# A change to a kernel

A Trainium2 kernel in raw Bass. Each change is traced through the code before it is run; then its result is given, and at the end why.

## The inputs

From the reference program:

~~~python
D_MODEL = 1024
BATCH = 1
SEQ = 512
DEPTH = 2
CTX_LEN = 256
GRID_W = 64
Q_BLOCK = 128
ROPE_THETA = 10000.0
EPS = 1e-6
F_GROUPS = 4
F_GROUP_DIM = 128
F_WIDTH = F_GROUPS * F_GROUP_DIM
MLA_HEADS = 8
MLA_Q_RANK = 256
MLA_KV_RANK = 256
MLA_NOPE_DIM = 64
MLA_ROPE_DIM = 32
MLA_QK_DIM = MLA_NOPE_DIM + MLA_ROPE_DIM
MLA_V_DIM = 64
MLA_WIDTH = MLA_HEADS * MLA_V_DIM
GQA_HEADS = 8
GQA_KV_HEADS = 2
GQA_GROUP = GQA_HEADS // GQA_KV_HEADS
GQA_HEAD_DIM = 64
GQA_WIDTH = GQA_HEADS * GQA_HEAD_DIM
GQA_KV_WIDTH = GQA_KV_HEADS * GQA_HEAD_DIM
N_BRANCHES = 3
D_FF = 4 * D_MODEL
N_MOD = 6
KV_COLS = MLA_KV_RANK + MLA_ROPE_DIM + 2 * GQA_KV_WIDTH
KV_SPLITS = (MLA_KV_RANK, MLA_KV_RANK + MLA_ROPE_DIM, MLA_KV_RANK + MLA_ROPE_DIM + GQA_KV_WIDTH)
REST_SPLITS = (F_WIDTH, F_WIDTH + MLA_Q_RANK, F_WIDTH + MLA_Q_RANK + GQA_WIDTH)
IN_COLS = KV_COLS + F_WIDTH + MLA_Q_RANK + GQA_WIDTH + N_BRANCHES * D_MODEL
HEAD_DIM = 64
N_A_LAYERS = DEPTH // 2
MEM_HEADS = 4
def setup_inputs(seed=0):
    out = dict(first_inputs(seed))
    for name, value in second_inputs(seed + 1).items():
        if name != "x":
            out[name + "_2"] = value
    return out
def setup_inputs(seed=0):
    import zlib
    import numpy as np
    out = dict(_drawn_inputs(seed))
    spreads = {}
    factors = {'ctx': 7.273,
     'b_ada': 4.072,
     'b_gate': 8.0,
     'mla_q_g': 8.0,
     'mla_kv_g': 8.0,
     'w_uq': 6.29,
     'w_uk': 6.879,
     'gqa_q_g': 8.0,
     'gqa_k_g': 8.0,
     'a_norm_2': 3.991,
     'a_q_norm_2': 8.0,
     'a_k_norm_2': 7.757,
     'a_lambda_q1_2': 3.689,
     'a_subln_2': 7.095,
     'kv_norm_2': 8.0,
     'b_norm_2': 8.0,
     'mem_norm_2': 8.0,
     'mem_q_norm_2': 8.0,
     'mem_k_norm_2': 8.0}
    for name, (base, spread) in spreads.items():
        noise = np.random.default_rng([zlib.crc32(name.encode()), seed]).standard_normal(out[name].shape)
        drawn = base * np.exp(spread * noise) if base else spread * noise
        out[name] = __import__('jax').numpy.asarray(drawn.astype(out[name].dtype))
    for name, factor in factors.items():
        out[name] = (out[name] * factor).astype(out[name].dtype)
    return out
~~~

## The kernel

This version passes the check below. Parts that the changes do not touch are left out, as marked.

~~~python
from collections import namedtuple
from contextlib import ExitStack, contextmanager
import itertools
from math import sqrt
import numpy as np
import concourse.bass as bass
from concourse import mybir
F32 = mybir.dt.float32
F32R = mybir.dt.float32r
I32 = mybir.dt.int32
ALU = mybir.AluOpType
ACT = mybir.ActivationFunctionType
AX_X = mybir.AxisListType.X
ds = bass.ds
P = 128
D = 1024
KD = D // P
S, M = 512, 256
T = S + M
XT, CT, NT = S // P, M // P, T // P
DEPTH = 2
# ... lines 22 to 33 left out
DFF = 4 * D
# ... lines 35 to 43 left out
MEM_W = MEM_H * HD
# ... lines 45 to 52 left out
        self.sem, self.n = sem, 0
class Chain:
    def __init__(self, sem):
        self.sem, self.base, self.k = sem, 0, 0
    def link(self, eng, ins):
        self.k += 1
        ins.then_inc(self.sem, 1)
        eng.wait_ge(self.sem, self.base + self.k)
# ... lines 61 to 78 left out
def build(nc, A, out):
    ctx = ExitStack()
    with ctx:
# ... lines 82 to 96 left out
        X = placed("X", NT, D)
        HT = placed("HT", KD, T)
        ring = [placed(f"ring{s}", SLOT) for s in range(SLOTS)]
        U = placed("U", 34128)
# ... lines 101 to 109 left out
        def view(at, *shape):
            n = int(np.prod(shape))
            v = U[:, at:at + n]
            if len(shape) == 2:
                return v.rearrange("p (a b) -> p a b", b=shape[1])
            if len(shape) == 3:
                return v.rearrange("p (a b c) -> p a b c", b=shape[1], c=shape[2])
            return v
        P1 = view(0, NT, GATE_COL)
        O = view(0, NT, D)
        MIX = view(0, KD, T)
# ... lines 121 to 126 left out
        at_att = at_ft + 8 * T
# ... lines 128 to 131 left out
        XN = view(at_xn, D)
        XN_SPARE = view(at_ft, D)
        ps = ctx.enter_context(nc.psum_tensor("ps", [P, 8, 512], F32))
# ... lines 135 to 147 left out
        xn_ready = signal("xn_ready")
# ... lines 149 to 152 left out
        turn_done = signal("turn_done")
        turn_taken = signal("turn_taken")
        hi_ready = signal("hi_ready")
        ht_ready = signal("ht_ready")
# ... lines 157 to 159 left out
        scales_ready = signal("scales_ready")
        wo_loaded = signal("wo_loaded")
# ... lines 162 to 204 left out
        dve_chain = Chain(ctx.enter_context(nc.semaphore("dve_chain")))
# ... lines 206 to 211 left out
        def slot(s, k, n, at=0):
            return ring[s][:, at:at + k * n].rearrange("p (k n) -> p k n", n=n)
        def columns(w, k, width, base=0):
# ... lines 215 to 244 left out
        def gemm(G, mms, evac, depth, split=None, join=True, ready=None, loads=None, macs=None, behind=None, between=None):
# ... lines 246 to 500 left out
            def take(self, dve, slot_index):
                u = self.unit(slot_index)
                if u is None:
                    return
                l, part, half = self.units[u]
                dve.wait_ge(mac_summed.sem, self.base + u + 1)
                if part % 3 == 2:
                    dve.wait_ge(mac_bias.sem, 32 * (self.row_base + self.rows[u + 1]))
                    dve.tensor_tensor(MAC_ROW[0:2, :], ps[0:2, self.bank, :], MAC_ROW[0:2, :], ALU.add).then_inc(mac_taken.sem, 1)
                else:
                    at = part * KD + half * 4
                    m = modc[:, l, at:at + 4, 0:self.conds]
                    sums = ps[:, self.bank, 0:8].rearrange("p (a b) -> p a b", b=2)[:, :, 0:self.conds]
                    dve.tensor_tensor(m, m, sums, ALU.add).then_inc(mac_taken.sem, 1)
# ... lines 515 to 527 left out
        MV = stat[:, 32:44].rearrange("p (t c) -> p t c", c=2)
        RSTD = stat[:, 44:50]
        SHIFT = stat[:, 122:128]
# ... lines 531 to 574 left out
        def turn_tile(pe, p, n, xn, bank):
            pe.wait_ge(xn_ready.sem, p.xn + n + 1)
            if n >= 2:
                pe.wait_ge(turn_taken.sem, p.taken + n - 1)
            for k in range(KD):
                last = pe.transpose(ps[:, bank + k // 4, k % 4 * P:(k % 4 + 1) * P], xn[:, k * P:(k + 1) * P], ident[:, :])
            last.then_inc(turn_done.sem, 1)
        def place_tile(act, p, l, part, t, bank):
            who = 0 if t < XT else 1
            tokens = slice(t * P, (t + 1) * P)
            act.wait_ge(turn_done.sem, p.turned + t + 1)
            for k in range(KD):
                last = act.activation(HT[:, k, tokens], ps[:, bank + k // 4, k % 4 * P:(k % 4 + 1) * P], ACT.Identity,
                                      scale=modc[:, l, (part + 1) * KD + k, who:who + 1],
                                      bias=modc[:, l, part * KD + k, who:who + 1])
            last.then_inc(turn_taken.sem, 1)
            act.wait_ge(turn_taken.sem, p.taken + t + 1)
            act.activation(HT_HI[:, :, tokens], HT[:, :, tokens], ACT.Copy).then_inc(hi_ready.sem, 1)
        def gain_tile(act, p, n, t, bank):
            tokens = slice(t * P, (t + 1) * P)
            act.wait_ge(turn_done.sem, p.turned + n + 1)
            for k in range(KD):
                last = act.activation(HT[:, k, tokens], ps[:, bank + k // 4, k % 4 * P:(k % 4 + 1) * P], ACT.Identity,
                                      scale=gains[:, int(t >= XT), k:k + 1])
# ... lines 599 to 681 left out
        def fourier(nt):
            groups = [(0, XT, S, 1, f) for f in range(4)] + [(XT, CT, M, S // M, f) for f in range(4) if nt > XT]
# ... lines 684 to 688 left out
            with block() as b:
# ... lines 690 to 721 left out
                def _(act):
                    def sums(i):
                        t0, n, toks, step, f = groups[i]
                        half = toks // 2
                        for trig in range(2):
# ... lines 727 to 729 left out
                            act.activation(to[:, half + 1:toks], src[:, half - 1:0:-1], ACT.Copy,
                                           scale=(1 - 2 * trig) * sqrt(step)).then_inc(evac_done.sem, 1)
# ... lines 732 to 758 left out
        def turn(dve, src, first, second, cos, sin, tmps, done=None):
# ... lines 760 to 865 left out
        def up(nt, nq):
# ... lines 867 to 869 left out
            groups = []
# ... lines 871 to 944 left out
        RX = [P1[:, 2 * i:2 * i + 2, 0:256] for i in range(2)]
        RC = [view(at_pr + 2560 + i * 256, 1, 256) for i in range(2)]
# ... lines 947 to 953 left out
        def attend(l, nq):
# ... lines 955 to 1009 left out
            with block(False) as b:
# ... lines 1011 to 1020 left out
                def _(pe):
# ... lines 1022 to 1070 left out
                    def values(g):
                        h, j = g // UH, g % UH
                        past(pe, p_split, psp_0, g + 1)
                        if j == 0:
                            past(pe, v_split, vs_0, values_at[h + 1])
                            past(pe, o_taken, o_0, h - 1)
                        if j == 6:
                            past(pe, o_taken, o_0, h)
                        va, vb, hi, lo = VA[h % 2], VB[h % 2], PH[g % PB], PL[g % PB]
                        for i in range(2 if j == 6 else 1):
                            t = XT + i if j == 6 else j
                            c = slice(i * M, (i + 1) * M) if j == 6 else slice(0, S)
                            o = ps[:, 7, 0:M] if j == 6 else ps[:, 5 + h % 2, :]
                            for n, (lhsT, rhs) in enumerate(((va, hi), (va, lo), (vb, hi))):
                                last = pe.matmul(o, lhsT[:, t, :], rhs[:, c], start=(n == 0 and t in (0, XT) and t == (XT if j == 6 else 0)),
                                                 stop=(n == 2 and t == NT - 1))
                        last.then_inc(pv_done.sem, 1)
# ... lines 1088 to 1112 left out
                def _(act):
                    def piece(h, i):
# ... lines 1115 to 1117 left out
                        for what, tiles, at in piece_parts(h, i):
                            c0, c1 = tiles[0] * P, (tiles[-1] + 1) * P
# ... lines 1120 to 1136 left out
                    def inverse_sums(h, part):
# ... lines 1138 to 1144 left out
                        act.activation(r, r, ACT.Exp, scale=-1.0).then_inc(r_ready.sem, 1)
# ... lines 1146 to 1159 left out
                def _(dve):
                    def piece_rest(h, i):
# ... lines 1162 to 1169 left out
                        for what, tiles, at in piece_parts(h, i):
                            c0, c1 = tiles[0] * P, (tiles[-1] + 1) * P
# ... lines 1172 to 1195 left out
                    def output(h, part):
                        r = h % 2 * HD
                        v, ones = slice(r, r + HD), slice(HD - r, P - r)
                        bank, rec, c0, c1 = ((5 + h % 2, RX, 0, S), (7, RC, S, T))[part]
                        past(dve, r_ready, r_0, h * (1 + ctx) + part + 1)
                        o, s, rec = in_256(ps[v, bank, 0:c1 - c0]), in_256(ps[ones, bank, 0:c1 - c0]), rec[h % 2]
                        dve_chain.link(dve, dve.tensor_tensor(s, s, rec[ones], ALU.mult))
                        dve_chain.link(dve, dve.scalar_tensor_tensor(rec[v], s, 2.0, rec[ones], ALU.subtract, ALU.mult))
                        last = dve.scalar_tensor_tensor(in_256(OT[v, h // 2, c0:c1]), o, -1.0, rec[v], ALU.mult, ALU.mult)
                        if part == ctx:
                            last.then_inc(o_taken.sem, 1)
# ... lines 1207 to 1227 left out
                def _(pool):
                    def rest(g):
# ... lines 1230 to 1235 left out
                        pool.tensor_tensor(PL[g % PB][:, :], PF[g % PB], PH[g % PB][:, :].bitcast(F32),
                                           ALU.subtract).then_inc(p_split.sem, 1)
                    def head_values(h, part):
# ... lines 1239 to 1248 left out
                        else:
                            pool.wait_ge(v_rounded.sem, vr_0 + n + 1)
                            pool.tensor_tensor(VB[p][:, :, cols], src, VA[p][:, :, cols].bitcast(F32),
                                               ALU.subtract).then_inc(v_split.sem, 1)
# ... lines 1253 to 1285 left out
        def x_again(l, nq):
            sp = nc.sync
            if l == 0:
                sp.dma_start(X[:, 0:XT, :], A["x"].rearrange("a (t p) d -> p (a t) d", p=P)).then_inc(x_back.sem, 16)
                sp.dma_start(X[:, XT:NT, :], A["ctx"].rearrange("a (t p) d -> p (a t) d", p=P)).then_inc(x_back.sem, 16)
                x_back.n += 32
            else:
                sp.dma_start(X[:, 0:XT, :], x_d).then_inc(x_back.sem, 16)
# ... lines 1294 to 1303 left out
        def gated(l, nq, macs):
            halves = [(0, 512), (512, T)] if nq == NT else [(0, 512)]
            G = 3 * len(halves)
# ... lines 1307 to 1315 left out
            def evac(b, n):
                @b.scalar
                def _(act):
                    def body(i):
                        for s in range(2):
                            for g in range(G):
                                br, (c0, c1) = g % 3, halves[g // 3]
                                act.wait_ge(mm_done.sem, i * (2 * G) + mm_done.n + s * G + g + 1)
                                act.activation(SIG[br][:, 0:c1 - c0], ps[:, 2 * br, 0:c1 - c0], ACT.Sigmoid,
                                               bias=bgate[:, g // 3, ds(i * 2 + s + br * KD, 1)]).then_inc(act_done.sem, 1)
                    loop(n, body)
                @b.vector
                def _(dve):
                    for i in range(n // 2):
                        for s in range(2):
                            for g in range(G):
                                br, (c0, c1) = g % 3, halves[g // 3]
                                dve.wait_ge(act_done.sem, i * (2 * G) + act_done.n + s * G + g + 1)
                                y, sig = ps[:, 2 * br + 1, 0:c1 - c0], SIG[br][:, 0:c1 - c0]
                                acc = ACC[:, 0:c1 - c0]
                                mix = MIX[:, ds(i * 2 + s, 1), c0:c1].rearrange("p a b -> p (a b)")
                                if br == 0:
                                    dve.wait_ge(evac_done.sem, i * (2 * G) + evac_done.n + s * G + g)
                                    dve.tensor_tensor(acc, sig, y, ALU.mult).then_inc(evac_done.sem, 1)
                                else:
                                    dve_chain.link(dve, dve.tensor_tensor(sig, sig, y, ALU.mult))
                                    dve.wait_ge(evac_done.sem, i * (2 * G) + evac_done.n + s * G + g)
                                    dve.tensor_tensor(acc if br == 1 else mix, acc, sig, ALU.add).then_inc(evac_done.sem, 1)
# ... lines 1344 to 1353 left out
            def loads(sp, free):
# ... lines 1355 to 1357 left out
                sp.wait_ge(mac_stored.sem, 16 * (macs.row_base + 2))
                for who in range(2):
                    sp.dma_start(G_ROWS[:, who, :], mod_d[l, who, 2 * D:3 * D].partition_broadcast(P)).then_inc(g_loaded.sem, 16)
                sp.dma_start(WO1, rows(A["w_o"][l])[:, :, 512:1024]).then_inc(wo_loaded.sem, 16)
# ... lines 1362 to 1364 left out
                macs.sp(sp, KD)
# ... lines 1366 to 1371 left out
            gemm(G, mms, evac, 3, (("gpsimd", "gpsimd"), 24 * P, GATE_W, 6), False, ready, loads, macs)
            act_done.n += KD * G
            return G
# ... lines 1375 to 1389 stand in the diff
            with block(False) as b:
                @b.tensor
                def _(pe):
                    for i, (t, h) in enumerate(order):
                        if i == 0:
                            pe.wait_ge(ring_full[0].sem, ring_full[0].n + 16)
# ... lines 1396 to 1417 stand in the diff
                        i = place[t, h]
                        x = X[:, t, h * 512:(h + 1) * 512]
# ... lines 1420 to 1426 stand in the diff
                    def norms(t, i):
                        dve.wait_ge(wo_taken.sem, wo_taken.n + i + 1)
                        spread(dve, p, t, EPS, 2 * t)
                        if t == 0:
# ... lines 1431 to 1446 stand in the diff
                        norms(t, residual(t, 1))
                @b.scalar
                def _(act):
                    for t in range(nq):
# ... lines 1451 to 1478 stand in the diff
                sg.n += 2 * nq
            for sg in (w_rounded[1], w_split[1]):
# ... lines 1481 to 1485 left out
        CH = 4
        CHUNKS = DFF // (CH * P)
        WN = KD * CH * P
        at_a = at_xn + D
        A_HI = [rounded_view(f"a_hi{c}", "U", at, CH, T) for c, at in enumerate((at_a, 0))]
        A_LO = [rounded_view(f"a_lo{c}", "U", at, CH, T) for c, at in enumerate((at_a + CH * T, CH * T))]
        W_HI = [rounded_view(f"w_hi{c}", "U", at, WN) for c, at in enumerate((at_a + 2 * CH * T, KD * T))]
# ... lines 1493 to 1495 left out
        z_ready, z_taken = scores_ready, o_done
        def w1_chunk(sp, l, s, c):
            sp.dma_start(slot(s, KD, CH * P), rows(A["w1"][l])[:, :, c * CH * P:(c + 1) * CH * P]).then_inc(ring_full[s].sem, 16)
        def w2_chunk(sp, l, s, c, halves=1):
            n = CH // halves
            for i in range(halves):
                first = (c * CH + i * n) * P
                sp.dma_start(slot(s, n, D, i * n * D), A["w2"][l][first:first + n * P, :].rearrange(
                    "(k p) n -> p k n", k=n)).then_inc((late_full if i else ring_full[s]).sem, 16)
# ... lines 1505 to 1518 stand in the diff
            xn = XN if more else view(32448, D)
            def half_of(i):
                return slice(i * WN // 2, (i + 1) * WN // 2)
            def weights(s, tile, n0, n1, w2):
                shape = "p (k n) -> p k n"
                width = D if w2 else CH * P
# ... lines 1525 to 1527 left out
            with block(False) as b:
                @b.sync
                def _(sp):
                    sp.wait_ge(z_ready.sem, wo_done_at)
                    w1_chunk(sp, l, W1, 1)
                    sp.wait_ge(ht_ready.sem, mix.ht + nq)
                    sp.wait_ge(mac_stored.sem, mac_stored.n)
                    for who in range(2):
                        sp.dma_start(G_ROWS[:, who, :], mod_d[l, who, 5 * D:6 * D].partition_broadcast(P)
                                     ).then_inc(g_loaded.sem, 16)
                    for i, name in enumerate(("ln2_g", "ln2_b")):
                        sp.dma_start(GB_ROWS[:, i, :], A[name][l].partition_broadcast(P)).then_inc(gb_loaded.sem, 16)
# ... lines 1540 to 1551 stand in the diff
                    small(l + 1, b)
                    b.sync(lambda sp: store_hi(sp, p))
                    @b.sync
                    def _(sp):
                        sp.dma_start(x_d, X[:, 0:XT, :]).then_inc(x_stored.sem, 16)
                @b.tensor
                def _(pe):
# ... lines 1559 to 1571 stand in the diff
                                for j, (lhsT, rhs) in enumerate(parts(hi, lo, *x)):
                                    last = pe.matmul(ps[:, g % 4, 0:c1 - c0], lhsT, rhs,
                                                     start=(k + j == 0), stop=(k == KD - 1 and j == 2))
                            last.then_inc(h_ready.sem, 1)
                    def products(z, c, s, tiles, start, stop):
# ... lines 1577 to 1579 left out
                            *weights(s, k, h * 512, (h + 1) * 512, True))]
                        for j, (lhsT, rhs) in enumerate(pairs):
# ... lines 1582 to 1601 stand in the diff
                        products(z, LAST - 1, W2, range(CH), True, False)
                    for n, t in enumerate(mem):
                        turn_tile(pe, p, n, X[:, t, :], 2 * n)
                    for half in range(2):
                        pe.wait_ge(split[W1].sem, split[W1].n + CHUNKS + half)
                        for z in range(4):
                            last = products(z, LAST, W1, range(half * CH // 2, (half + 1) * CH // 2), False, half == 1)
                            if half:
                                last.then_inc(z_ready.sem, 1)
                    for z in range(Z):
                        if z >= 4:
                            output(z, (LAST - 1) * Z, [(LAST - 1, W2), (LAST, W1)])
                        if z % 2 == 0 and z >= 4:
# ... lines 1615 to 1626 stand in the diff
                            act.wait_ge(late_full.sem, late_full.n + 16)
                        else:
                            act.wait_ge(ring_full[s].sem, ring_full[s].n + 16 * (n + 1))
                        act.activation(W_HI[s][:, w], ring[s][:, w], ACT.Copy).then_inc(rounded[s].sem, 1)
                    for c in range(CHUNKS):
                        if c == 4 and not more:
                            second_turns(act)
# ... lines 1634 to 1648 stand in the diff
                        round_(W1, LAST + half, half_of(half))
                    def placed(t):
                        if more:
                            place_tile(act, p, l + 1, 0, t, 2 * (t % 2))
# ... lines 1653 to 1656 left out
                    for t in range(nq):
# ... lines 1658 to 1661 left out
                        act.wait_ge(scales_ready.sem, scales_ready.n + t + 1)
                        if t:
                            act.wait_ge(turn_done.sem, p.turned + first + t)
                        if more:
                            act.activation(xn, X[:, t, :], ACT.Identity, scale=RSTD[:, t:t + 1],
                                           bias=SHIFT[:, t:t + 1]).then_inc(xn_ready.sem, 1)
                        else:
                            act.activation(xn, X[:, t, :], ACT.Copy, scale=RSTD[:, t:t + 1]).then_inc(xn_ready.sem, 1)
                    for t in range(nq - 2, nq):
                        placed(t)
# ... lines 1672 to 1681 stand in the diff
                    def rest(s, n, w=slice(0, WN)):
# ... lines 1683 to 1693 stand in the diff
                    for c in range(CHUNKS):
                        if c == 4 and not more:
                            second_angles(dve)
                        if c == 5:
                            for n, t in enumerate(mem):
                                spread(dve, p, t, EPS, n, True)
# ... lines 1700 to 1707 stand in the diff
                                    rest(W1, 0)
                            hidden(c, g)
                        if c == 0:
                            dve.wait_ge(g_loaded.sem, g_loaded.n + 32)
                        for z in range(Z):
                            if z == next_w1 and 0 < c < LAST:
                                rest(W1, c)
                            if 0 < c < LAST:
                                output((c - 1) * Z, z)
# ... lines 1717 to 1719 left out
                    for t in range(nq):
                        for h in range(2):
                            output((LAST - 1) * Z, 2 * t + h)
                        dve.wait_ge(z_taken.sem, z_taken.n + (LAST - 1) * Z + 2 * t + 2)
                        spread(dve, p, t, EPS, first + 2 * t)
                        gain_bias(dve, t)
                        spread(dve, p, t, EPS, first + 2 * t + 1, not more)
                        dve.tensor_scalar(SHIFT[:, t:t + 1], MV[:, t, 0:1], RSTD[:, t:t + 1], -1.0, ALU.mult,
# ... lines 1728 to 1741 stand in the diff
                rounded[s].n += n + halves - 1
                split[s].n += n + halves - 1
# ... lines 1744 to 1764 left out
        MK = [X[:, XT:NT, 0:512], view(18432, CT, 512)]
# ... lines 1766 to 1787 left out
        def second_loads(sp):
            sp.dma_start(X[:, XT:NT, :], A["mem_2"].rearrange("a (t p) d -> p (a t) d", p=P)).then_inc(loaded.sem, 16)
# ... lines 1790 to 1869 left out
        def features(tiles, src, dst, func, w_hi, by="vector", beside=None, hi=None, lo=None, scale=1.0, join=True, gain=None,
# ... lines 1871 to 1874 left out
            def evac(b, n):
                @b.scalar
                def _(act):
                    for g in range(2 * tiles):
# ... lines 1879 to 1881 left out
                        if hi:
                            act.activation(dst[:, g, :], ps[:, g % 4, :], func, scale=scale)
                            act.activation(hi[g][:, :], ps[:, g % 4, :], func, scale=scale).then_inc(evac_done.sem, 1)
# ... lines 1885 to 1901 left out
        class HeadNorms:
# ... lines 1903 to 1934 left out
            def turned(self, dve):
# ... lines 1936 to 1951 left out
        class Out:
            order = [6, 7, 0, 1, 2, 3, 4, 5]
# ... lines 1954 to 1969 left out
            def rest(self, dve, i):
                for n, k in enumerate(self.order):
                    dve.wait_ge(w_rounded[i].sem, self.rounded[i] + n + 1)
                    dve.tensor_tensor(self.lo[i][:, k, :], slot(i, KD, 512)[:, k, :], OUT_W[self.l][i][k][:, :].bitcast(F32),
                                      ALU.subtract).then_inc(w_split[i].sem, 1)
# ... lines 1975 to 2023 left out
        class Entry:
# ... lines 2025 to 2035 left out
            def norm(self, dve, t):
# ... lines 2037 to 2039 left out
                if 2 <= t < XT:
                    dve.wait_ge(turn_done.sem, self.p.turned + t - 1)
                dve.tensor_scalar(self.source(t), X[:, t, :], RSTD[:, t:t + 1], None, ALU.mult).then_inc(xn_ready.sem, 1)
            def place(self, act, t):
                act.wait_ge(turn_done.sem, self.p.turned + t + 1)
# ... lines 2045 to 2058 left out
                last.then_inc(turn_taken.sem, 1)
            def rest(self, pool, t):
                pool.wait_ge(turn_taken.sem, self.p.taken + t + 1)
# ... lines 2062 to 2069 left out
                last.then_inc(ht_ready.sem, 1)
# ... lines 2071 to 2079 left out
            def weights_rest(self, pool, q):
                pool.wait_ge(w_rounded[0].sem, self.rounded + q + 1)
                c = slice(q * 768, (q + 1) * 768)
                pool.tensor_tensor(LO[0][:, c], ring[0][:, c], B_W[0][:, c].bitcast(F32),
                                   ALU.subtract).then_inc(w_split[0].sem, 1)
# ... lines 2085 to 2115 left out
        def softmaxes(l, qm, out):
# ... lines 2117 to 2121 left out
            base = list(itertools.accumulate([0] + [len(u) for u in units]))
# ... lines 2123 to 2192 left out
            with block(False) as b:
# ... lines 2194 to 2205 left out
                def _(pe):
# ... lines 2207 to 2230 left out
                    def scores(g):
                        if g >= LAST:
                            return
                        c, i, j, c0 = flat[g]
# ... lines 2235 to 2245 left out
                    def values(g):
                        c, i, j, c0 = flat[g]
                        w, n = jobs[c], S - c0
                        past(pe, p_split, psp_0, g + 1)
                        if i == 0:
                            past(pe, v_split, vs_0, v_index[diffs[c]] + 1)
                            past(pe, o_taken, o_0, c - 1)
                            for h, d in enumerate(heads_done):
                                if ms_at[h] < base[c] and ms_bank[h] == 5 + 2 * (c % 2):
                                    past(pe, rr_ready, rr_0, h + 1)
                        hi, lo = P2H[g % PB], P2L[g % PB]
                        vh, vl = ((VMH[l][w.head % 2], VML[l][w.head % 2]) if w.mem
                                  else (VDH[w.head % 2], VDL[w.head % 2]))
                        o, sums = ps[:, 4 + 2 * (c % 2), c0:S], ps[:, 5 + 2 * (c % 2), c0:S]
                        end = i == len(units[c]) - 1
                        for q, (lhsT, rhs) in enumerate(((vh, hi), (vh, lo), (vl, hi))):
                            last = pe.matmul(o, lhsT[:, j, :], rhs[:, 0:n], start=(i == q == 0), stop=(end and q == 2))
                        if not w.mem:
                            for q, rhs in enumerate((hi, lo)):
                                last = pe.matmul(sums, ONES[:, :], rhs[:, 0:n], start=(i == q == 0), stop=(end and q == 1))
                        last.then_inc(pv_done.sem, 1)
# ... lines 2267 to 2294 left out
                def _(act):
# ... lines 2296 to 2302 left out
                    def exponentials(g):
# ... lines 2304 to 2307 left out
                        c0 = flat[g][3]
# ... lines 2309 to 2351 left out
                def _(dve):
# ... lines 2353 to 2378 left out
                    def output(c):
                        w, o, r = jobs[c], ps[:, 4 + 2 * (c % 2), :], R2S[c % 2]
                        dve.wait_ge(r_ready.sem, r_0 + c + 1)
                        if w.mem:
                            v, _ = mem_rows(c)
                            dve.tensor_tensor(chunk(c)[v], o[v], r[v], ALU.mult).then_inc(o_taken.sem, 1)
                        elif w.comp == 0:
                            past(dve, y_ready, y_0, w.head - 1)
                            dve.tensor_tensor(ON[w.head % 2], o, r, ALU.mult).then_inc(o_taken.sem, 1)
                        else:
                            dve_chain.link(dve, dve.scalar_tensor_tensor(r, o, lam[:, 2:3], r, ALU.mult, ALU.mult))
                            dve.wait_ge(o_taken.sem, o_0 + c)
                            on = ON[w.head % 2]
                            dve.tensor_tensor(on, on, r, ALU.add).then_inc(o_taken.sem, 1)
# ... lines 2393 to 2511 left out
        def sticks(out):
            kinds = [[Stick(2, 0), Stick(3, 256)], [Stick(1, 0)], [Stick(0, 0)]]
            sizes = [384, 384, 512]
            place = {s.block: (k, s.at) for k, kind in enumerate(kinds) for s in kind}
# ... lines 2516 to 2566 left out
                    def values(u):
                        if not 0 <= u < LAST:
                            return
                        pair = u // UP
                        past(pe, p_split, psp_0, u + 1)
                        if u % UP == 0:
                            past(pe, v_split, v_0, pair + 1)
                            past(pe, o_taken, o_0, pair - 1)
                            pe.matmul(ps[:, 6 + pair % 2, :], ZEROS[:, :], Q6H[pair][:, :], start=True, stop=False)
                        for h in range(2):
                            hi, lo = EH[u % EB][:, h, :], EL[u % EB][:, h, :]
                            vh, vl = VSH[pair % 2][h], VSL[pair % 2][h]
                            for i, s in enumerate(kinds[u % UP]):
                                c = slice(s.at, s.at + S - s.block * P)
                                for n, (lhsT, rhs) in enumerate(((vh, hi), (vh, lo), (vl, hi))):
                                    last = pe.matmul(ps[:, 6 + pair % 2, s.block * P:S], lhsT[:, s.block, :], rhs[:, c],
                                                     start=False, stop=(u % UP == UP - 1 and h == 1 and n == 2))
                        last.then_inc(pv_done.sem, 1)
# ... lines 2585 to 2639 left out
                    def output(pair):
                        dve.wait_ge(pv_done.sem, pv_0 + (pair + 1) * UP)
                        dve.tensor_tensor(ot[:, pair, :], ps[:, 6 + pair % 2, :], GT[1][:, pair, :],
                                          ALU.mult).then_inc(o_taken.sem, 1)
                        dve.wait_ge(o_taken.sem, o_0 + pair + 1)
                        dve.tensor_copy(Y2H[1][:, pair, :], ot[:, pair, :]).then_inc(y_cast.sem, 1)
# ... lines 2646 to 2909 left out
    scale = 1.0 / sqrt(S * P)
# ... lines 2911 to 2937 left out
~~~

## The check

Each version is built for the chip and then run in the instruction-level simulator with its race detector on. The run must end, and the outputs must be finite and agree with the reference within bounds. A version can fail by a data race, a semaphore race, a deadlock, NaN or inf, wrong values, a read of memory that it has not written, or a refusal by the build. The simulator fills memory that was never written with NaN and refuses most reads of bytes that still belong to an earlier tile.

## Change 1, to the kernel above

~~~diff
--- before.py
+++ after.py
@@ -1375,15 +1375,19 @@
         WO1 = view(at_att, KD, 512)
         SUMS = view(at_att + 4096, 2, 512)
         TIMES = ALPHA * ALPHA
-        def wo_bank(t):
-            return 4 + 2 * (1 - t % 2)
-        def mix_xn(t):
-            return XN if t < 4 else view(at_att + 4096 + t % 2 * D + D, D)
-        def mix_turn_bank(t):
-            return 2 * (t % 2) if t < 4 else wo_bank(t)
+        def wo_bank(l, t):
+            return 4 + 2 * (t % 2 if l else 1 - t % 2)
+        def mix_xn(l, t):
+            return XN if t < 3 - l else view(at_att + 4096 + t % 2 * D + D, D)
+        def mix_late(l):
+            return {2: 2, 4: 3} if l else {3: 4, 6: 5}
+        def mix_turn_bank(l, t):
+            return wo_bank(l, t) if t in mix_late(l).values() else 2 * (t % 2)
         def mix_norm(l, nq, G, macs):
-            order = [(0, 0), (1, 0), (0, 1), (1, 1)] + [(t, h) for t in range(2, nq) for h in range(2)]
+            order = ([(0, 0), (0, 1), (1, 0), (1, 1)] if l else [(0, 0), (1, 0), (0, 1), (1, 1)]) + [(t, h) for t in range(2, nq) for h in range(2)]
             place = {th: i for i, th in enumerate(order)}
+            second = place[0, 1]
+            late = mix_late(l).values()
             mixed, mixed_now = evac_done, evac_done.n
             p = tile_pass(nq, 2 * nq)
             wo_done, wo_taken = z_ready, z_taken
@@ -1396,22 +1400,20 @@
                             pe.wait_ge(mixed.sem, mixed_now - G + 3)
                         if i == 1:
                             pe.wait_ge(mixed.sem, mixed_now)
+                        if i == second:
+                            pe.wait_ge(wo_loaded.sem, wo_loaded.n + 16)
                         if i == 2:
                             macs.pe(pe, KD - 1)
                             macs.all_taken(pe)
-                            pe.wait_ge(wo_loaded.sem, wo_loaded.n + 16)
                         if t >= 2:
                             pe.wait_ge(wo_taken.sem, wo_taken.n + place[t - 2, h] + 1)
                         w = WO1 if h else slot(0, KD, 512)
                         for k in range(KD):
-                            last = pe.matmul(ps[:, wo_bank(t) + h, :], MIX[:, k, t * P:(t + 1) * P], w[:, k, :],
+                            last = pe.matmul(ps[:, wo_bank(l, t) + h, :], MIX[:, k, t * P:(t + 1) * P], w[:, k, :],
                                              start=(k == 0), stop=(k == KD - 1))
                         last.then_inc(wo_done.sem, 1)
                         if h == 0 and t >= 2:
-                            turn_tile(pe, p, t - 2, mix_xn(t - 2), mix_turn_bank(t - 2))
-                    if nq == XT:
-                        for t in range(nq - 2, nq):
-                            turn_tile(pe, p, t, mix_xn(t), mix_turn_bank(t))
+                            turn_tile(pe, p, t - 2, mix_xn(l, t - 2), mix_turn_bank(l, t - 2))
                 @b.vector
                 def _(dve):
                     def residual(t, h):
@@ -1420,7 +1422,7 @@
                         dve.wait_ge(wo_done.sem, wo_done.n + i + 1)
                         if t:
                             dve.wait_ge(wo_taken.sem, wo_taken.n + place[t - 1, h] + 1)
-                        dve_chain.link(dve, dve.tensor_tensor(SUMS[:, h, :], ps[:, wo_bank(t) + h, :],
+                        dve_chain.link(dve, dve.tensor_tensor(SUMS[:, h, :], ps[:, wo_bank(l, t) + h, :],
                                                               G_ROWS[:, 0 if t < XT else 1, h * 512:(h + 1) * 512], ALU.mult))
                         dve.scalar_tensor_tensor(x, x, ALPHA, SUMS[:, h, :], ALU.mult, ALU.add).then_inc(wo_taken.sem, 1)
                         return i
@@ -1431,16 +1433,20 @@
                             dve.wait_ge(gb_scaled.sem, gb_scaled.n + 2)
                         gain_bias(dve, t)
                         spread(dve, p, t, TIMES * EPS, 2 * t + 1)
-                        if 0 < t < 4:
-                            dve.wait_ge(turn_done.sem, p.turned + t)
-                        dve.tensor_scalar(mix_xn(t), X[:, t, :], MV[:, t, 0:1], RSTD[:, t:t + 1],
-                                          ALU.subtract, ALU.mult).then_inc(xn_ready.sem, 1)
+                        dve.tensor_scalar(SHIFT[:, t:t + 1], MV[:, t, 0:1], RSTD[:, t:t + 1], -1.0, ALU.mult,
+                                          ALU.mult).then_inc(scales_ready.sem, 1)
                     dve.wait_ge(g_loaded.sem, g_loaded.n + 32)
                     dve.wait_ge(x_back.sem, x_back.n)
                     residual(0, 0)
-                    residual(1, 0)
-                    macs.take(dve, KD - 1)
-                    norms(0, residual(0, 1))
+                    if l == 0:
+                        residual(1, 0)
+                        macs.take(dve, KD - 1)
+                        norms(0, residual(0, 1))
+                    else:
+                        i = residual(0, 1)
+                        macs.take(dve, KD - 1)
+                        norms(0, i)
+                        residual(1, 0)
                     norms(1, residual(1, 1))
                     for t in range(2, nq):
                         residual(t, 0)
@@ -1451,28 +1457,31 @@
                         if t == 2:
                             macs.all_taken(act)
                         if t >= 2:
-                            place_tile(act, p, l, 3, t - 2, mix_turn_bank(t - 2))
+                            place_tile(act, p, l, 3, t - 2, mix_turn_bank(l, t - 2))
                         root(act, p, t, 2 * t)
                         root(act, p, t, 2 * t + 1)
+                        act.wait_ge(scales_ready.sem, scales_ready.n + t + 1)
+                        if t in ((1,) if l else (1, 2, 5)):
+                            act.wait_ge(turn_done.sem, p.turned + (4 if t == 5 else t))
+                        act.activation(mix_xn(l, t), X[:, t, :], ACT.Identity, scale=RSTD[:, t:t + 1],
+                                       bias=SHIFT[:, t:t + 1]).then_inc(xn_ready.sem, 1)
                         if t == 1:
                             act.wait_ge(ring_full[1].sem, ring_full[1].n + 16)
                             act.activation(W_HI[1][:, :], ring[1][:, 0:WN], ACT.Copy).then_inc(w_rounded[1].sem, 1)
-                    if nq == XT:
-                        for t in range(nq - 2, nq):
-                            place_tile(act, p, l, 3, t, mix_turn_bank(t))
                 @b.gpsimd
                 def _(pool):
                     pool.wait_ge(gb_loaded.sem, gb_loaded.n + 32)
                     for i in range(2):
                         pool.tensor_scalar(GB_ROWS[:, i, :], GB_ROWS[:, i, :], ALPHA, None, ALU.mult).then_inc(gb_scaled.sem, 1)
                     for t in range(nq):
-                        if t < 4:
+                        if t not in late:
                             rest_tile(pool, p, t)
                         if t == 0:
                             pool.wait_ge(w_rounded[1].sem, w_rounded[1].n + 1)
                             pool.tensor_tensor(W_LO[1], ring[1][:, 0:WN], W_HI[1][:, :].bitcast(F32),
                                                ALU.subtract).then_inc(w_split[1].sem, 1)
             wo_done_at = wo_done.n + 2 * nq
+            scales_ready.n += nq
             for sg in (ring_full[0], ring_full[1], wo_loaded):
                 sg.n += 16
             for sg in (wo_done, wo_taken):
@@ -1505,14 +1514,21 @@
         def mlp(l, nq, mix, wo_done_at):
             halves = [(0, 512), (512, T)] if nq == NT else [(0, 512)]
             nh = len(halves)
+            first_halves = [(c, c + 256) for c in range(0, nq * P, 256)]
             G, Z = CH * nh, 2 * nq
+            def halves_of(c):
+                return halves if c else first_halves
+            def groups(c):
+                return CH * len(halves_of(c))
+            def at(c, g=0):
+                return g + sum(groups(i) for i in range(c))
             h_ready, h_taken, a_ready = mm_done, evac_done, dve_done
             rounded, split = w_rounded, w_split
             next_w2, next_w1 = min(3, G // 2), 4
             W1, W2 = 0, 1
             LAST = CHUNKS - 1
             more = l + 1 < DEPTH
-            late = range(4, nq)
+            late = mix_late(l)
             mem = [] if more else range(XT, NT)
             first = len(mem)
             p = tile_pass(nq + first, 2 * nq + first)
@@ -1540,12 +1556,12 @@
                     for c in range(1, CHUNKS):
                         if c == 2 and not more:
                             second_loads(sp)
-                        sp.wait_ge(h_ready.sem, h_ready.n + c * G)
+                        sp.wait_ge(h_ready.sem, h_ready.n + at(c))
                         if c > 1:
                             w1_chunk(sp, l, W1, c)
                             sp.wait_ge(z_ready.sem, z_ready.n + (c - 1) * Z)
                         w2_chunk(sp, l, W2, c - 1)
-                    sp.wait_ge(h_ready.sem, h_ready.n + CHUNKS * G)
+                    sp.wait_ge(h_ready.sem, h_ready.n + at(CHUNKS))
                     w2_chunk(sp, l, W1, LAST, 2)
                     first_loads(sp, lambda s: sp.wait_ge(z_ready.sem, z_ready.n + LAST * Z))
                 if more:
@@ -1559,13 +1575,16 @@
                     def hidden(c):
                         w = W1 if c else W2
                         pe.wait_ge(split[w].sem, split[w].n + c)
-                        for g in range(G):
-                            f, (c0, c1) = g % CH, halves[g // CH]
+                        for g in range(groups(c)):
+                            f, (c0, c1) = g % CH, halves_of(c)[g // CH]
+                            if c == 0 and g in late:
+                                turn_tile(pe, mix, late[g], mix_xn(l, late[g]), mix_turn_bank(l, late[g]))
                             if c == 0 and g % CH == 0:
-                                pe.wait_ge(ht_ready.sem, mix.ht + (4 if g == 0 else nq))
-                            if c == 0 and g in (1, 2) and g - 1 < len(late):
-                                turn_tile(pe, mix, late[g - 1], mix_xn(late[g - 1]), mix_turn_bank(late[g - 1]))
-                            pe.wait_ge(h_taken.sem, h_taken.n + c * G + g - 3)
+                                pe.wait_ge(ht_ready.sem, mix.ht + c1 // P)
+                            if c == 0 and g in (0, 2):
+                                pe.wait_ge(turn_taken.sem, mix.taken + nq - 3 + g // 2)
+                            if at(c, g) >= 3:
+                                pe.wait_ge(h_taken.sem, h_taken.n + at(c, g) - 3)
                             for k in range(KD):
                                 hi, lo = weights(w, k, f * P, (f + 1) * P, False)
                                 x = HT_HI[:, k, c0:c1], HT_LO[:, k, c0:c1]
@@ -1582,20 +1601,20 @@
                             last = pe.matmul(ps[:, 4 + z % 4, :], lhsT, rhs, start=(start and j == 0),
                                              stop=(stop and j == len(pairs) - 1))
                         return last
-                    def output(z, at, chunks):
-                        pe.wait_ge(z_taken.sem, z_taken.n + at + z - 3)
+                    def output(z, base, chunks):
+                        pe.wait_ge(z_taken.sem, z_taken.n + base + z - 3)
                         for i, (c, s) in enumerate(chunks):
                             last = products(z, c, s, range(CH), i == 0, i == len(chunks) - 1)
                         last.then_inc(z_ready.sem, 1)
                     hidden(0)
                     for c in range(1, LAST):
                         hidden(c)
-                        pe.wait_ge(a_ready.sem, a_ready.n + c * G)
+                        pe.wait_ge(a_ready.sem, a_ready.n + at(c))
                         pe.wait_ge(split[W2].sem, split[W2].n + c)
                         for z in range(Z):
                             output(z, (c - 1) * Z, [(c - 1, W2)])
                     hidden(LAST)
-                    pe.wait_ge(a_ready.sem, a_ready.n + CHUNKS * G)
+                    pe.wait_ge(a_ready.sem, a_ready.n + at(CHUNKS))
                     pe.wait_ge(split[W2].sem, split[W2].n + LAST)
                     for z in range(4):
                         pe.wait_ge(z_taken.sem, z_taken.n + (LAST - 1) * Z + z - 3)
@@ -1615,12 +1634,13 @@
                             turn_tile(pe, p, first + z // 2 - 2, xn, 2 * (z // 2 % 2))
                     for t in range(nq - 2, nq):
                         turn_tile(pe, p, first + t, xn, 2 * (t % 2))
+                placed_at = {2: 2, 3: 3} if l else late
                 @b.scalar
                 def _(act):
                     def relu(c, g):
-                        c0, c1 = halves[g // CH]
-                        act.wait_ge(h_ready.sem, h_ready.n + c * G + g + 1)
-                        act.wait_ge(a_ready.sem, a_ready.n + c * G + g - 1)
+                        c0, c1 = halves_of(c)[g // CH]
+                        act.wait_ge(h_ready.sem, h_ready.n + at(c, g) + 1)
+                        act.wait_ge(a_ready.sem, a_ready.n + at(c, g) - 1)
                         act.activation(RELU[:, g % 2, 0:c1 - c0], ps[:, g % 4, 0:c1 - c0], ACT.Relu).then_inc(h_taken.sem, 1)
                     def round_(s, n, w=slice(0, WN)):
                         if n == CHUNKS:
@@ -1634,15 +1654,16 @@
                         if c == 5:
                             for n, t in enumerate(mem):
                                 root(act, p, t, n)
-                        for g in range(G):
-                            if g == next_w2:
+                        for g in range(groups(c)):
+                            if c == 0 and g in placed_at:
+                                t = placed_at[g]
+                                place_tile(act, mix, l, 3, t, mix_turn_bank(l, t))
+                            if g == (next_w2 if c else max(late) + 1):
                                 if c:
                                     round_(W2, c - 1)
                                 else:
                                     round_(W1, 0)
                             relu(c, g)
-                            if c == 0 and g in (1, 2) and g - 1 < len(late):
-                                place_tile(act, mix, l, 3, late[g - 1], mix_turn_bank(late[g - 1]))
                         if 0 < c < LAST:
                             round_(W1, c)
                     for half in range(2):
@@ -1672,10 +1693,10 @@
                 @b.vector
                 def _(dve):
                     def hidden(c, g):
-                        f, (c0, c1) = g % CH, halves[g // CH]
+                        f, (c0, c1) = g % CH, halves_of(c)[g // CH]
                         r = RELU[:, g % 2, 0:c1 - c0]
                         hi, lo = A_HI[c % 2][:, f, c0:c1], A_LO[c % 2][:, f, c0:c1]
-                        dve.wait_ge(h_taken.sem, h_taken.n + c * G + g + 1)
+                        dve.wait_ge(h_taken.sem, h_taken.n + at(c, g) + 1)
                         dve_chain.link(dve, dve.tensor_tensor(r, r, r, ALU.mult))
                         dve_chain.link(dve, dve.tensor_copy(hi, r))
                         dve.tensor_tensor(lo, r, hi.bitcast(F32), ALU.subtract).then_inc(a_ready.sem, 1)
@@ -1683,11 +1704,11 @@
                         dve.wait_ge(rounded[s].sem, rounded[s].n + n + 1)
                         dve.tensor_tensor(W_LO[s][:, w], ring[s][:, w], W_HI[s][:, w].bitcast(F32),
                                           ALU.subtract).then_inc(split[s].sem, 1)
-                    def output(at, z):
+                    def output(base, z):
                         t, h = z // 2, z % 2
                         x = X[:, t, h * 512:(h + 1) * 512]
-                        dve.wait_ge(z_ready.sem, z_ready.n + at + z + 1)
-                        dve.wait_ge(z_taken.sem, z_taken.n + at + z - 1)
+                        dve.wait_ge(z_ready.sem, z_ready.n + base + z + 1)
+                        dve.wait_ge(z_taken.sem, z_taken.n + base + z - 1)
                         dve_chain.link(dve, dve.tensor_tensor(PROD[h], ps[:, 4 + z % 4, :],
                                                               G_ROWS[:, 0 if t < XT else 1, h * 512:(h + 1) * 512], ALU.mult))
                         dve.tensor_tensor(x, x, PROD[h], ALU.add).then_inc(z_taken.sem, 1)
@@ -1700,8 +1721,8 @@
                                 dve.tensor_scalar(X[:, t, :], X[:, t, :], RSTD[:, t:t + 1], None,
                                                   ALU.mult).then_inc(xn_ready.sem, 1)
                         dve.wait_ge(z_ready.sem, z_ready.n + (c - 1) * Z)
-                        for g in range(G):
-                            if g == next_w2:
+                        for g in range(groups(c)):
+                            if g == (next_w2 if c else max(late) + 1):
                                 if c:
                                     rest(W2, c - 1)
                                 else:
@@ -1728,14 +1749,14 @@
                                           ALU.mult).then_inc(scales_ready.sem, 1)
                 @b.gpsimd
                 def _(pool):
-                    for t in late:
+                    for t in late.values():
                         rest_tile(pool, mix, t)
                     for n, t in enumerate(mem):
                         rest_tile(pool, p, t, n)
                     for t in range(nq):
                         rest_tile(pool, p, t, first + t)
             for sg in (h_ready, h_taken, a_ready):
-                sg.n += CHUNKS * G
+                sg.n += at(CHUNKS)
             for sg in (z_ready, z_taken):
                 sg.n += LAST * Z
             for s, n, halves in ((W1, CHUNKS, 2), (W2, LAST, 1)):
~~~

### Trace

1. Hunks in order.
- `wo_bank(l,t)`: l=0 gives 6,4,6,4,6,4; l=1 gives 4,6,4,6.
- `mix_xn`: l=0 puts tiles 0-2 in XN, 3 at at_att+6144, 4 at +5120, 5 at +6144. l=1 puts 0-1 in XN, 2 at +5120, 3 at +6144.
- `mix_late`: {3:4, 6:5} and {2:2, 4:3}. These tiles turn in wo banks, the others in 0-1 or 2-3.
- `mix_norm`: l=1 gets a new order, and the `wo_loaded` wait moves to `second`. The closing turns and places for nq=4 go.
- The xn write moves from Vector to Scalar through SHIFT and `scales_ready`.
- Pool skips late tiles; `scales_ready.n += nq` is new.
- `mlp`: chunk 0 runs in 256-token pieces (12 groups at l=0, 8 at l=1), counts go through `at(c,g)`, late turns and places move, chunk 1's rounding moves to g=7 or g=5, and `output` renames its parameter.

2. Does the l=1 order start on a bank still in use? (0,0) writes bank 4, which gated reads at br=2. G=3, so the i=0 wait is mixed_now-3+3 = mixed_now, meaning every product has been consumed. Bank 5 at i=1 waits mixed_now too. At l=0, (0,0) writes bank 6 after mixed_now-3, and gated's own groups use only banks 0-5. Banks 6 and 7 at l=1 come at i=2 and later, after `macs.all_taken(pe)`.

3. Is WO1 loaded before its first read? `second` is 1 at l=1 and 2 at l=0, each the index of (0,1). Could the earlier wait deadlock against mac unit KD-1? The WO1 DMA directly follows the G_ROWS DMAs on SP. Vector's `g_loaded` wait already precedes `take(KD-1)`, so that dependence cannot run through the last unit.

4. Vector order at l=1: residual(0,0), (0,1), take, norms(0), (1,0), (1,1). `wo_taken` counts 1,2,3,4 match `place`. The take waits for sums that PE issues at i=2, and PE reaches i=2 without needing norms. PE at (2,0) needs place[0,0]+1=1, at (2,1) 2, at (3,0) 3. SUMS reuse waits place[t-1,h]+1. No cycle.

5. The scale path. Vector writes SHIFT[t] and increments; Scalar waits `scales_ready.n + t + 1`. X[t] was written by gain_bias, and the following spread reads it on Vector before SHIFT. RSTD is written by Vector in `spread` and used by Vector for SHIFT before the increment, so Scalar's read follows a completion. SHIFT has six columns, enough for nq=6. The operands match the ones mlp uses for `ACT.Identity` and are SBUF fp32 pointers, legal there. Algebraically X·r - mean·r is the old result. The count advances by nq once, before mlp reads it. The advance after mlp stands in unprinted lines.

6. xn reuse on Scalar. At l=0, t=1 waits turned+1 and t=2 waits turned+2, so XN is free. t=3 goes to +6144 and t=4 to +5120. t=5 overwrites tile 3's buffer after turned+4. At l=1, t=1 waits turned+1; 2 and 3 have their own buffers. SUMS ends at at_att+5120, so it does not touch these buffers.

7. Deadlock between place and turn in `mix_norm`? Scalar t=1 waits for turn 0, which PE issues after (2,0), needing wo_taken 1. Scalar t=2 (l=0) needs turn 1, after (3,0), needing place[1,0]+1=2. Scalar t=5 places tile 3, turned after (5,0), which needs residual(3,0) and xn 3, both earlier. Turn n waits for taken n-1: tile 2 takes banks 0-1 after tile 0 was placed, tile 3 banks 2-3 after tile 1. At l=1 the block ends with tiles 0 and 1 placed and 2, 3 pending, matching Pool's skip.

8. Chunk 0, l=0. g=0 waits ht+2 and taken+3: tile 2 has left banks 0-1. g=2 waits taken+4: tile 3 has left 2-3. g=3 turns tile 4 into 6-7, whose residual preceded xn 4. g=4 waits ht+4. g=6 turns tile 5 into 4-5. g=8 waits ht+6, which Pool gives after Scalar's place at g=3 and g=6. Scalar at g=6 has done relu 0-5; PE at g=5 needs h_taken 2, so the turn is reached.

9. Chunk 0, l=1. g=0 waits taken+1 and ht+2. g=2 turns tile 2 (needs taken+1), then waits taken+2, freeing banks 2-3. Scalar places tile 3 at g=3, though PE turns it at g=4: is that a cycle? PE at g=3 waits h_taken 0, and the turn at g=4 stands before the ht wait and before the h_taken wait of 1. It needs only xn and taken+2. So relu(3) is not required, and the early place releases ht+4. No cycle.

10. Counts. at(1)=12 or 8, at(2)=20 or 12. Both first sizes are multiples of 4 and 2, so bank g%4 and RELU g%2 keep rotating. The h_taken wait index-3 frees the bank's user four back; a_ready index-1 frees RELU two back. SP, PE and the final `sg.n += at(CHUNKS)` agree. Outputs in banks 4-7 follow ht+nq, so late turns have been read. The function `at` is not shadowed, since `output` was renamed.

11. Late xn buffers now live to g=6 (l=0) or g=4 (l=1). What writes U meanwhile? Scalar rounds chunk 1 into W_HI[0] only at g=7 or g=5, after placing the last late tile, which waits for its turn; Vector's W_LO[0] follows that rounding. A_HI[0], A_LO[0] and RELU are written from g=0. Their distance from at_att+5120 to +7168 depends on at_xn and other offsets left out. The old code had tile 5 unread while group 0's and 1's writes could run, so those parts, 512 columns wide at f=0, are clear of its buffer. Parts f=2 and f=3 are not shown clear. The printed lines neither prove nor refute an overlap.

12. Columns. Scalar writes HT tokens of tiles 2 and 3 (or 4 and 5) while PE reads 0:256 (or 0:512), disjoint. Matmul outputs of 256 columns fit one bank. DMA into G_ROWS still waits ht+nq.

13. Weighing: no printed wait is missing and no cycle was found. The riskiest new access is the late xn buffer held across more groups. Its overwrite by W_HI[0] is closed by `if g == (next_w2 if c else max(late) + 1)` behind `place_tile`. The residual risk is a data race of the A_HI[0]/A_LO[0] writes against that buffer, through unprinted offsets. The forecast is a pass.

Verdict before the run: it passes the check (chance of passing: 80 in 100).

### Result

The version passed the check. It also gave the right result on a Trainium2 chip.

## Why change 1 passed

A near version failed with a data race:

~~~text
RaceCondition: Single-core race (core 0)
WRITE(w_hi0_87) without proper synchronization with prior op READ(U) which is PE instruction #3831, but this WRITE is only synchronized with PE instructions through #3758.
Prior Instruction I-8847 :  PE Matmult wait:S[turn_taken]>=10 out=[dt.float32@ps_set+2048:[[4096, 128], [1, 128]]] in=[dt.float32@ident_set:[[128, 128], [1, 128]], dt.float32@U_set+29376:[[34128, 128], [1, 128]]] start_tensor_calc=True stop_tensor_calc=True is_transpose=True tile_size=(128, 128) tile_position=(0, 0) 
[cut]
~~~

From that version to this one (the hunks that bear on the fault; 4 others are left out):

~~~diff
--- before.py
+++ after.py
@@ -1659,5 +1659,5 @@
                                 t = placed_at[g]
                                 place_tile(act, mix, l, 3, t, mix_turn_bank(l, t))
-                            if g == next_w2:
+                            if g == (next_w2 if c else max(late) + 1):
                                 if c:
                                     round_(W2, c - 1)
@@ -1723,5 +1723,5 @@
                         dve.wait_ge(z_ready.sem, z_ready.n + (c - 1) * Z)
                         for g in range(groups(c)):
-                            if g == next_w2:
+                            if g == (next_w2 if c else max(late) + 1):
                                 if c:
                                     rest(W2, c - 1)
~~~

The easiest break is the normalised copy of tile 5 at `l == 0`. It waits in U until PE turns it at group 6 of chunk 0, while Scalar must also round chunk 1's weights into `W_HI[0]`, which overlays that part of U. The line that holds is `if g == (next_w2 if c else max(late) + 1)`. With late {3: 4, 6: 5}, rounding comes at g = 7, after `place_tile` at g = 6 has waited on `turn_done` for tile 5.

The near version used `if g == next_w2`, and `min(3, G // 2)` is 3. Scalar placed tile 4 and rounded at once, without having waited for tile 5's turn. The message names a write of `w_hi0_87` unordered with PE transpose I-8847, which writes at `ps_set+2048`, or bank 4. That is `wo_bank(0, 5)`, so tile 5 is the likely tile. `turn_taken>=10` fits `p.taken + 4` if `p.taken` is 6, a base not printed.

Vector's `rest` moved by the same condition. Left at g = 3, it would await a rounding that Scalar issues only after relu(5), which needs Vector's groups (not run). Before the change, `g in (1, 2)` kept both late turns ahead of g = 3. The deciding rule comes from the message: the write must be ordered after PE's read.

The trace in hindsight. The forecast was right. Step 11 decided it: it found the rounding of chunk 1 into `W_HI[0]` held behind `place_tile` at g = 7 or 5, which is what the near version lacked. One detail there is false: "512 columns wide at f=0". Groups 0 and 1 of the old chunk 0 are f = 0 and f = 1. The other counts recompute: 12 and 8 groups, at(2) 20 and 12, the banks, and the turn and taken waits.

Step 11's open doubt, A_HI[0] and A_LO[0] against the late buffers, rested on left-out offsets; the pass settles it for the simulator's race detector, and the chip run gave the right result. Steps 3 and 5 also leaned on left-out lines, for the mac units and the later `scales_ready` advance.

To carry over. When a change delays the last read of a buffer that shares storage with a later tensor, find every writer of the overlay, on any engine, and check that each is ordered after that read's completion (here behind the wait on `turn_done`), moving the dependent step on the next engine with it.
